# A change to a kernel

A Trainium2 kernel in raw Bass. Each change is traced through the code before it is run; then its result is given, and at the end why.

## The inputs

From the reference program:

~~~python
D_MODEL = 1024
BATCH = 1
SEQ = 256
DEPTH = 1
DEC_BATCH = 1
DEC_SEQ = 1024
PAST_LEN = 128
N_META = 16
D_MIX = D_MODEL
HG_WIDTH = D_MIX // 2
HG_HEADS = 4
HG_HEAD_DIM = HG_WIDTH // HG_HEADS
CONV_WIDTH = D_MIX - HG_WIDTH
CONV_KERNEL = 31
CONV_PAD = (CONV_KERNEL - 1) // 2
CHUNK = 32
META_PAD = (-N_META) % CHUNK
D_FF = 2816
FFN_RES = 0.5
Z_WIDTH = 5 * HG_WIDTH + 2 * CONV_WIDTH
RMS_EPS = 1e-6
LN_EPS = 1e-5
kernel_name = 'hymba_hgrn2_conformer_encoder'
_drawn_inputs = setup_inputs
def setup_inputs(seed: int = 0) -> dict:
    key = jax.random.key(seed)
    ks = jax.random.split(key, 24)
    f32 = jnp.float32
    def nrm(k, shape, scale):
        return jax.random.normal(k, shape, f32) * scale
    def gain(k, shape):
        return 1.0 + 0.02 * jax.random.normal(k, shape, f32)
    return {
        'x_prompt': nrm(ks[0], (BATCH, SEQ, D_MODEL), 1.0),
        'x_sample': nrm(ks[1], (DEC_BATCH, DEC_SEQ, D_MODEL), 1.0),
        'meta_tokens': nrm(ks[2], (N_META, D_MODEL), 1.0),
        'ffn1_norm': gain(ks[3], (DEPTH, D_MODEL)),
        'ffn1_w_gate': nrm(ks[4], (DEPTH, D_MODEL, D_FF), D_MODEL ** -0.5),
        'ffn1_w_up': nrm(ks[5], (DEPTH, D_MODEL, D_FF), D_MODEL ** -0.5),
        'ffn1_w_down': nrm(ks[6], (DEPTH, D_FF, D_MODEL), D_FF ** -0.5),
        'mix_norm': gain(ks[7], (DEPTH, D_MODEL)),
        'w_in': nrm(ks[8], (DEPTH, D_MODEL, Z_WIDTH), D_MODEL ** -0.5),
        'lb_logits': nrm(ks[9], (DEPTH + 1, 2, HG_WIDTH), 0.5),
        'hg_norm': gain(ks[10], (DEPTH, HG_WIDTH)),
        'conv_w': nrm(ks[11], (DEPTH, CONV_KERNEL, CONV_WIDTH), CONV_KERNEL ** -0.5),
        'conv_b': nrm(ks[12], (DEPTH, CONV_WIDTH), 0.02),
        'conv_ln_g': gain(ks[13], (DEPTH, CONV_WIDTH)),
        'conv_ln_b': nrm(ks[14], (DEPTH, CONV_WIDTH), 0.02),
        'w_out': nrm(ks[15], (DEPTH, D_MIX, D_MODEL), D_MIX ** -0.5),
        'ffn2_norm': gain(ks[16], (DEPTH, D_MODEL)),
        'ffn2_w_gate': nrm(ks[17], (DEPTH, D_MODEL, D_FF), D_MODEL ** -0.5),
        'ffn2_w_up': nrm(ks[18], (DEPTH, D_MODEL, D_FF), D_MODEL ** -0.5),
        'ffn2_w_down': nrm(ks[19], (DEPTH, D_FF, D_MODEL), D_FF ** -0.5),
        'final_norm': gain(ks[20], (D_MODEL,)),
    }
def setup_inputs(seed=0):
    import zlib
    import numpy as np
    out = dict(_drawn_inputs(seed))
    spreads = {}
    factors = {'ffn1_norm': 6.535,
     'mix_norm': 4.339,
     'lb_logits': 3.378,
     'hg_norm': 23.09,
     'conv_b': 33.768,
     'conv_ln_g': 200.0,
     'conv_ln_b': 200.0,
     'ffn2_norm': 22.413,
     'final_norm': 25.639}
    for name, (base, spread) in spreads.items():
        noise = np.random.default_rng([zlib.crc32(name.encode()), seed]).standard_normal(out[name].shape)
        drawn = base * np.exp(spread * noise) if base else spread * noise
        out[name] = __import__('jax').numpy.asarray(drawn.astype(out[name].dtype))
    for name, factor in factors.items():
        out[name] = (out[name] * factor).astype(out[name].dtype)
    return out
~~~

## The kernel

This version passes the check below. Parts that the changes do not touch are left out, as marked.

~~~python
from contextlib import ExitStack, contextmanager
import numpy as np
import concourse.bass as bass
from concourse import mybir
F32 = mybir.dt.float32
F32R = mybir.dt.float32r
U8 = mybir.dt.uint8
ACT = mybir.ActivationFunctionType
ALU = mybir.AluOpType
P = 128
META = 16
PROMPT = 256
SAMPLE = 1024
T = META + PROMPT + SAMPLE
DATA = PROMPT + SAMPLE
# ... lines 16 to 20 left out
W = 512
HEADS = 4
NCH = DATA // P
PCH = PROMPT // P
LEVELS = (1, 2, 4, 8, 16, 32, 64)
# ... lines 26 to 28 left out
LN_EPS = 1e-5
BUF = T * 4
GLU_LEN = META + PROMPT + PAD + META + SAMPLE + PAD
GLU_B = (GLU_LEN * 4 + 31) // 32 * 32
COUT_LEN = PROMPT + PAD + META + SAMPLE
# ... lines 34 to 37 left out
COL_PIECES = [(0, 512), (512, 1024), (1024, DATA)]
# ... lines 39 to 48 left out
for _name, _n in ([("v", len(V_PIECES)), ("diag", 3)] + [(h, 3) for h in LEVELS]
# ... lines 50 to 55 left out
REC_BASE = (3, 4)
PE_FIRST = [2, 2, 2, 2, 2, 2, 2, 2, 2, 2, 2, 2, 2, 2]
TAPS_BEFORE = {0: 2, 1: 2, 2: 2, 3: 2}
TAPS_NOW = {4: 3, 5: 2, 6: 2, 7: 3, 8: 2, 9: 2, 10: 3, 11: 2, 12: 2, 13: 2}
# ... lines 60 to 66 stand in the diff
    return 0 if c == PCH else c
class Count:
    def __init__(self):
        self.fixed, self.i, self.per = 0, None, 0
    def now(self, more=0):
        return self.fixed + more if self.i is None else self.i * self.per + (self.fixed + more)
    def add(self, n=1):
# ... lines 74 to 87 left out
def encoder(nc, x_prompt, x_sample, meta_tokens, ffn1_norm, ffn1_w_gate, ffn1_w_up, ffn1_w_down, mix_norm,
# ... lines 89 to 91 left out
    with ctx:
# ... lines 93 to 117 left out
        T1, T2 = at("T1", [T], F32, o_t1), at("T2", [T], F32, o_t2)
        XT = at("XT", [NCH, D], F32, o_hid)
        XM = at("XM", [D], F32, o_r)
        STG = at("STG", [P], F32, o_xl)
        CWS = at("CWS", [W], F32, o_xl + 512)
# ... lines 123 to 128 stand in the diff
        YB = at("YB", [HEADS, T], F32, o_xl)
        CR = at("CR", [4, T], F32, o_xl + HEADS * BUF)
        CSQ = at("CSQ", [4, T], F32, o_xh + HEADS * BUF)
        SQ0 = at("SQ0", [NCH, D], F32, o_xh)
# ... lines 133 to 135 left out
        for n, shape, dt, size in (("ident", [P], F32, 4), ("ones", [P], F32, 4), ("masks", [len(LEVELS), P], U8, 1),
                                   ("VM", [P], F32, 4), ("COL", [NVEC], F32, 4), ("CWT", [4, TAPS], F32, 4),
                                   ("LB", [8], F32, 4), ("OLB", [8], F32, 4), ("LBM", [8], F32, 4),
                                   ("FL", [2, NCH], F32, 4), ("RS", [NCH + 1], F32, 4), ("RH", [NCH], F32, 4)):
            small[n] = at(n, shape, dt, take(int(np.prod(shape)) * size))
        ident, ones, masks, VM, COL, CWT, LB, OLB, LBM, FL, RS, RH = (small[n] for n in (
            "ident", "ones", "masks", "VM", "COL", "CWT", "LB", "OLB", "LBM", "FL", "RS", "RH"))
        PS = ctx.enter_context(nc.psum_tensor("PS", [P, 4096], F32))
        SET = [PS[:, 0:1536], PS[:, 1536:3072]]
# ... lines 145 to 148 left out
        def sem(name):
            return ctx.enter_context(nc.semaphore(name))
        raw_loaded = [sem(f"raw_loaded{s}") for s in range(RING)]
        split_hi = [sem(f"split_hi{s}") for s in range(RING)]
        split_lo = [sem(f"split_lo{s}") for s in range(RING)]
        t_full = [sem(f"t_full{s}") for s in range(2)]
        t_free = [sem(f"t_free{s}") for s in range(2)]
        c_full = [sem(f"c_full{s}") for s in range(2)]
        c_free = [sem(f"c_free{s}") for s in range(2)]
        x_loaded = [sem(f"x_loaded{t}") for t in range(NCH + 1)]
        const_loaded, cw_loaded, masks_loaded = sem("const_loaded"), sem("cw_loaded"), sem("masks_loaded")
        ones_set, lb_exp, lb_step, pad_set = (sem(n) for n in (
            "ones_set", "lb_exp", "lb_step", "pad_set"))
        sq_ready, acc_ready, xh_ready, xl_ready, rms_ready, r_ready = (sem(n) for n in (
            "sq_ready", "acc_ready", "xh_ready", "xl_ready", "rms_ready", "r_ready"))
        rows_ready, ms_ready, diag_ready = sem("rows_ready"), sem("ms_ready"), sem("diag_ready")
        hms_ready, hdiag_ready = sem("hms_ready"), sem("hdiag_ready")
        silu_ready, prod_ready, hid_hi, hid_lo = (sem(n) for n in ("silu_ready", "prod_ready", "hid_hi", "hid_lo"))
        h_saved, y_saved, c_saved, c_back, y_back = (sem(n) for n in ("h_saved", "y_saved", "c_saved", "c_back", "y_back"))
        h_back = [sem(f"h_back{n}") for n in range(KD)]
        (glu_sig, glu_ready, conv_ready, q_sig, q_ready, f_sig, kf_raw, kf_ready, f_ready, fb_sig, kb_raw, kb_ready,
         fb_ready, g_sig, bks_ready, osq_ready, orms_ready, ors_ready, yn_ready, y_ready) = (sem(n) for n in (
             "glu_sig", "glu_ready", "conv_ready", "q_sig", "q_ready", "f_sig", "kf_raw", "kf_ready", "f_ready",
             "fb_sig", "kb_raw", "kb_ready", "fb_ready", "g_sig", "bks_ready", "osq_ready", "orms_ready",
             "ors_ready", "yn_ready", "y_ready"))
# ... lines 174 to 182 stand in the diff
        HEAD_SLOTS = [0, 1, 2, 0, 1, 2, 1]
        FFN_UNITS = 6 * GROUPS
        OUT_SLOTS = [n % RING for n in range(KD)]
        RESIDUAL = {n: H[:, n, META:T] for n in (0, 1, 2, 6, 7)}
        RESIDUAL.update({3: R[:, META:T], 4: GLU[:, 0:DATA], 5: COUT[:, 0:DATA]})
        FFN1_S0, FFN2_S0 = 0, KD % RING
        def ffn_counts(uses, tiles=None):
            return [(u, 4) for u in uses] + [(t, 12) for t in tiles or []]
        def head_counts(uses, tiles=None):
# ... lines 192 to 194 left out
        def _(sp):
            for t in range(NCH):
                src = x_prompt[0, t * P:(t + 1) * P, :] if t < PCH else x_sample[0, (t - PCH) * P:(t - PCH + 1) * P, :]
                sp.dma_start(XT[:, t, :], src).then_inc(x_loaded[t], 16)
            uses = [Count() for _ in range(RING)]
            def load(s, src, dst):
                sp.wait_ge(split_hi[s], uses[s].now())
                sp.wait_ge(split_lo[s], uses[s].now())
                sp.sem_inc(sp_passed, 1)
                sp.dma_start(dst(WR[:, s, :]), src).then_inc(raw_loaded[s], 16)
# ... lines 205 to 207 left out
            def ffn(w_gate, w_up, w_down, s0):
# ... lines 209 to 215 left out
                def down(j):
                    rows = w_down[0].rearrange("(g c p) n -> g p c n", c=2, p=P)
                    for half in range(2):
                        src = rows[bass.ds(j, 1), :, :, half * 512:(half + 1) * 512].rearrange("g p c n -> (g p) c n")
# ... lines 220 to 242 left out
            for t in range(NCH):
                sp.wait_ge(xo_ready[t % 2], t // 2 + 1)
                dst = y_prompt[0, t * P:(t + 1) * P, :] if t < PCH else y_sample[0, (t - PCH) * P:(t - PCH + 1) * P, :]
                sp.dma_start(dst, XO[:, t, :]).then_inc(out_stored, 16)
            sp.wait_ge(out_stored, 16 * NCH)
        @block.gpsimd
        def _(pool):
            pool.memset(ones[:], 1.0).then_inc(ones_set, 1)
            pool.sem_inc(sc_free, 1)
            pool.dma_start(ident[:], ident_d).then_inc(const_loaded, 16)
            for row, src in ((G_FFN1, ffn1_norm), (G_MIX, mix_norm), (G_FFN2, ffn2_norm),
                             (HGN, hg_norm), (CB, conv_b), (LNG, conv_ln_g), (LNB, conv_ln_b)):
                n = src.shape[1] // P
                pool.dma_start(STG[row:row + n, :], src.rearrange("a (k p) -> (a k) p", p=P)).then_inc(const_loaded, 16)
# ... lines 257 to 264 left out
            def save_c(i):
                pool.wait_ge(conv_ready, i + 1)
                pool.sem_inc(pool_passed, 1)
# ... lines 268 to 271 left out
            def save_y(i):
                pool.wait_ge(y_ready, i + 1)
                pool.sem_inc(pool_passed, 1)
# ... lines 275 to 277 left out
                pool.sem_inc(sc_free, 1)
            with pool.Fori(0, EARLY) as i:
# ... lines 280 to 282 left out
            pool.wait_ge(c_saved, 32 * EARLY)
            for n in range(EARLY):
                pool.dma_start(YB[:, n, META:T], ysave[n]).then_inc(y_back, 16)
            for n in range(EARLY):
                pool.dma_start(CR[:, n, META:T], csave[n]).then_inc(c_back, 16)
            def residual_back(n):
                pool.dma_start(RESIDUAL[n], hsave[n][:, META:T]).then_inc(h_back[n], 16)
# ... lines 290 to 299 stand in the diff
        @block.tensor
        def _(pe):
            uses = [Count() for _ in range(RING)]
            tiles = [Count(), Count()]
            def claim(s):
                pe.wait_ge(t_free[s], tiles[s].now())
                tiles[s].add()
            def unit(s):
                pe.wait_ge(split_lo[s], uses[s].now(1))
# ... lines 309 to 316 left out
            def columns_in(count0):
                for t in range(-1, NCH):
# ... lines 319 to 327 left out
                    mm.then_inc(t_full[s], 1)
            pieces = [Count(), Count()]
            def small_piece(b):
                pe.wait_ge(c_free[b], pieces[b].now(1))
                pieces[b].add()
                return CB_[b]
            def row_sums(n, lo):
                pe.wait_ge(acc_ready, (KD - 1) * n)
                bank = small_piece(0)
                for c in ([] if lo else ["meta"]) + list(range(NCH)):
                    a, b = chunk_cols(c)
                    col = NCH if c == "meta" else c
# ... lines 340 to 372 left out
            def ffn(lo, s0, xnorm, hid0):
# ... lines 374 to 383 left out
                def down(even, chunks, after=None):
                    pe.wait_ge(hid_lo, chunks)
                    for half in range(2):
                        slot = nxt()
                        unit(slot)
                        for q in range(4):
# ... lines 390 to 394 left out
                            mm.then_inc(t_full[s], 1)
# ... lines 396 to 405 left out
            def rec(stage, h, chunks_between):
                base = h * (PIECES // 2)
                def piece(name, n):
                    q = STAGE[name] + n
                    pe.wait_ge(c_free[q % 2], base + (REC_BASE[q % 2] + q // 2 + 1))
                    return CB_[q % 2], c_full[q % 2]
# ... lines 412 to 423 left out
                if stage == 0:
                    pe.wait_ge(bks_ready, h + 1)
                    for n, (c0, c1) in enumerate(CHUNK_PIECES):
                        bank, full = piece("diag", n)
                        for c in range(c0, c1):
                            a, b = chunk_cols(c)
                            mm = nc.tensor.matmul(bank[:, (c - c0) * P:(c - c0 + 1) * P], KS[:, a:b], Q[:, a:b],
                                                  start=True, stop=True)
                        mm.then_inc(full, 1)
                    chunks_between(1)
# ... lines 434 to 447 stand in the diff
                                                      start=True, stop=True)
                        mm.then_inc(full, 1)
                if stage == 7:
                    pe.wait_ge(level_up, 7 * h + 7)
                    for name, pieces, A in (("tf", TF_PIECES, AF), ("tb", TB_PIECES, AB)):
                        for n, cs in enumerate(pieces):
                            if (name, n) in (("tf", 2), ("tb", 1)):
                                chunks_between(1)
                            bank, full = piece(name, n)
# ... lines 457 to 509 left out
            nc.tensor.transpose(SET[0][:, 0:NVEC], STG[0:NVEC, :], ident[0:NVEC, 0:NVEC]).then_inc(t_full[0], 1)
# ... lines 511 to 515 left out
            mm.then_inc(t_full[1], 1)
# ... lines 517 to 519 left out
            def head(i, z, r):
                for pos in range(7):
# ... lines 522 to 528 left out
                    for half in range(2):
# ... lines 530 to 541 left out
                        if z and half == 0:
                            claim(s)
                        if r:
                            chunks_between(PE_FIRST[2 * pos + half])
                            rec(2 * pos + half, i - 1, chunks_between)
                        if z and pos == 6 and half == 1:
                            chunks_between(2)
                            rec("v", i, chunks_between)
                        chunks_between(4)
                    if z:
                        ends[0].then_inc(t_full[s], 1)
                    if first:
                        row_sums(1, 0)
# ... lines 555 to 567 stand in the diff
                    mm = nc.tensor.matmul(SET[0][:, a:b], ones[:], T1[:, META + a:META + b], start=True, stop=True)
                mm.then_inc(t_full[0], 1)
            for slot in range(14):
                out = EARLY_OUT.get(slot)
                left = [0, EARLY if out else 0]
                def chunks_between(n):
                    for k in range(left[0], min(left[0] + n, left[1])):
                        if k == 0:
                            claim(out[1])
                        if slot == min(EARLY_OUT):
                            unit(EARLY_SLOTS[k])
                            pe.wait_ge(xl_ready, 2 * KD + k + 1)
                        mm = product(out[1], (EARLY_SLOTS[k], out[0] * P), lambda a, b: XH[:, k, a:b],
                                     lambda a, b: XL[:, k, a:b], blocks(META), k == 0, k == EARLY - 1)
                        if k == EARLY - 1:
                            mm.then_inc(t_full[out[1]], 1)
# ... lines 584 to 601 stand in the diff
            def out_chunks(n, ks):
                for k in ks:
                    mm = product(n % 2, (OUT_SLOTS[n], (k - EARLY) * P), lambda a, b: XH[:, k, a:b],
                                 lambda a, b: XL[:, k, a:b], blocks(META), k == HEADS, k == EARLY)
                if EARLY in ks:
                    mm.then_inc(t_full[n % 2], 1)
            conv_ks = range(HEADS, KD)
            pe.wait_ge(xl_ready, 3 * KD - 1)
            for n in range(2):
                unit(OUT_SLOTS[n])
                claim(n % 2)
# ... lines 613 to 625 left out
        def _(act):
            uses = [Count() for _ in range(RING)]
            tiles = [Count(), Count()]
            def split(s, settled=True, n=1024):
                act.wait_ge(raw_loaded[s], uses[s].now(1) * 16)
                if settled:
                    for b in range(2):
                        act.wait_ge(t_full[b], tiles[b].now())
                nc.scalar.activation(WH[:, s, 0:n], WR[:, s, 0:n], ACT.Copy).then_inc(split_hi[s], 1)
                uses[s].add()
            def roots(n, lo):
# ... lines 637 to 639 left out
                nc.scalar.activation(RS[:, 0:NCH], RS[:, 0:NCH], ACT.Sqrt).then_inc(rms_ready, 1)
# ... lines 641 to 643 left out
            def squared(n, k, lo):
                if k >= 2:
                    act.wait_ge(acc_ready, (KD - 1) * (n - 1) + k - 1)
                nc.scalar.activation((T1 if k else T2)[:, lo:T], H[:, k, lo:T], ACT.Square).then_inc(sq_ready, 1)
# ... lines 648 to 658 left out
            def ffn(lo, s0, hid0, final_norm_, gain, more):
# ... lines 660 to 684 left out
                for half in range(2):
                    if half == 0 or more:
                        split(nxt())
                    for q in range(4):
                        b, k = q % 2, 4 * half + q
                        tiles[b].add()
                        act.wait_ge(t_free[b], tiles[b].now())
# ... lines 692 to 701 left out
            for t in range(-1, NCH):
# ... lines 703 to 705 left out
                else:
                    ins = nc.scalar.activation(SQ0[:, t, :], XT[:, t, :], ACT.Square, accum_out=RS[:, t:t + 1])
                if t == NCH - 1:
                    ins.then_inc(rows_ready, 1)
                s = (t + 1) % 2
                tiles[s].add()
                if s == 1:
                    act.wait_ge(t_full[s], tiles[s].now())
                    nc.scalar.activation(H[:, :, META + t * P:META + (t + 1) * P],
                                         SET[s][:, 0:D].rearrange("p (k n) -> p k n", k=KD), ACT.Copy).then_inc(t_free[s], 1)
            split(FFN1_S0, settled=False)
            act.wait_ge(t_free[0], tiles[0].now())
            act.wait_ge(t_free[1], tiles[1].now())
# ... lines 719 to 722 left out
            def rec(stage, h):
                base = h * (PIECES // 2)
                def piece(name, n):
                    q = STAGE[name] + n
                    act.wait_ge(c_full[q % 2], base + (REC_BASE[q % 2] + q // 2 + 1))
                    return CB_[q % 2], c_free[q % 2]
# ... lines 729 to 732 left out
                if stage == "v":
                    for n, cs in enumerate(V_PIECES):
                        bank, free = piece("v", n)
                        if cs[0] == "meta":
                            nc.scalar.activation(VM[0:META, :], bank[0:META, 0:P], ACT.Copy)
# ... lines 738 to 743 stand in the diff
                            bank, free = piece(name, n)
                            at0 = n * 4 * P
                            if cs[0] == "meta":
                                nc.scalar.activation(dst[0:META, 0:P], bank[0:META, 0:P], ACT.Copy)
                                cs, at0, bank = cs[1:], at0 + P, bank[:, P:512]
                            nc.scalar.activation(dst[:, at0:at0 + len(cs) * P], bank[:, 0:len(cs) * P],
                                                 ACT.Copy).then_inc(free, 1)
                if stage == 9:
                    for n, (c0, c1) in enumerate(CHUNK_PIECES):
                        bank, free = piece("out", n)
                        nc.scalar.activation(BF[:, META + c0 * P:META + c1 * P], bank[:, 0:(c1 - c0) * P],
                                             ACT.Copy).then_inc(free, 1)
                    read_out("out")
                    nc.scalar.activation(SC[:, META:T], BF[:, META:T], ACT.Square).then_inc(osq_ready, 1)
# ... lines 758 to 760 left out
            def head(i, z, r):
                for pos in range(7):
# ... lines 763 to 776 left out
                    if pos in (1, 3, 4, 5, 6):
                        act.wait_ge(t_free[s], tiles[s].now())
                    if pos == 1:
                        nc.scalar.activation(T2[:], T2[:], ACT.Sigmoid).then_inc(glu_sig, 1)
                    if pos == 3:
                        nc.scalar.activation(T2[:, META:T], T1[:, META:T], ACT.Sigmoid).then_inc(q_sig, 1)
# ... lines 783 to 786 left out
                    if pos == 6:
                        nc.scalar.activation(T2[:, META:T], T1[:, META:T], ACT.Sigmoid).then_inc(g_sig, 1)
            def forget(i, lo, A, sig, raw, ready, ld):
                nc.scalar.activation(T2[:, lo:T], T1[:, lo:T], ACT.Sigmoid).then_inc(sig, 1)
                nc.scalar.activation(A[:, lo:T], T1[:, lo:T], ACT.Sigmoid, scale=-1.0).then_inc(raw, 1)
                act.wait_ge(raw, i + 1)
                olb = OLB[:, i + ld:i + ld + 1] if isinstance(i, int) else OLB[:, bass.ds(i + ld, 1)]
                nc.scalar.activation(A[:, lo:T], A[:, lo:T], ACT.Copy, scale=olb).then_inc(ready, 1)
# ... lines 795 to 798 left out
            def hi_part(n, src):
                nc.scalar.activation(XH[:, n, META:T], src, ACT.Copy).then_inc(xh_ready, 1)
            def swish(n):
                if n < 3:
                    act.wait_ge(cn, n + 1)
                else:
                    act.wait_ge(t_free[0], tiles[0].now())
# ... lines 806 to 809 left out
            for slot in range(14):
                if slot == 0:
                    for k in range(1, EARLY):
                        split(EARLY_SLOTS[k])
                    act.wait_ge(y_back, 16 * EARLY)
                    for n in range(EARLY):
# ... lines 816 to 820 left out
                if slot in EARLY_OUT:
                    tiles[EARLY_OUT[slot][1]].add()
                if slot == 3:
                    act.wait_ge(conv_ready, HEADS)
# ... lines 825 to 834 stand in the diff
                            act.wait_ge(t_free[0], tiles[0].now())
                        nc.scalar.activation(CSQ[:, n, META:T], CR[:, n, META:T], ACT.Square).then_inc(csq, 1)
                if slot == 7:
                    act.wait_ge(cms_ready, 1)
                    nc.scalar.activation(RS[:, 0:NCH], RS[:, 0:NCH], ACT.Sqrt).then_inc(croot_ready, 1)
# ... lines 840 to 845 left out
            hi_part(EARLY, YB[:, EARLY, META:T])
            for n in range(KD):
# ... lines 848 to 852 left out
                act.wait_ge(t_free[n % 2], tiles[n % 2].now())
# ... lines 854 to 860 left out
            for t in range(1, NCH, 2):
                if t == 1:
                    act.wait_ge(r_ready, 4)
                    for b in range(2):
                        act.wait_ge(c_free[b], pieces[b].now(1))
                nc.scalar.activation(XO[:, t, :], XO[:, t, :], ACT.Copy, scale=RS[:, t:t + 1]).then_inc(xo_ready[1], 1)
        @block.vector
        def _(dve):
            uses = [Count() for _ in range(RING)]
            tiles = [Count(), Count()]
            tt, stt, ts = nc.vector.tensor_tensor, nc.vector.scalar_tensor_tensor, nc.vector.tensor_scalar
            def split(s, n=1024):
                uses[s].add()
                dve.wait_ge(split_hi[s], uses[s].now())
                tt(WL[:, s, 0:n], WR[:, s, 0:n], WH[:, s, 0:n].bitcast(F32), ALU.subtract).then_inc(split_lo[s], 1)
            def tile(s):
                tiles[s].add()
                dve.wait_ge(t_full[s], tiles[s].now())
# ... lines 879 to 883 left out
            def mean_squares(n, lo):
                if n:
                    src = small_piece(0)
                else:
                    dve.wait_ge(rows_ready, 1)
                    src = RS
# ... lines 890 to 905 left out
            def diagonals(dst, r, ready):
                three = [P, NCH, P]
                tt(dst[:, META:T].rearrange("p (c t) -> p c t", t=P),
                   ident[:].rearrange("p (c t) -> p c t", c=1).broadcast_to(three),
                   r.rearrange("p (c t) -> p c t", t=1).broadcast_to(three), ALU.mult).then_inc(ready, 1)
# ... lines 911 to 1027 left out
            def raise_level(l):
                h = 1 << l
                for d, (A, B) in enumerate(((AF, BF), (AB, BB))):
                    F = decays(l, d)
                    with_meta = d == 0 and 2 * h <= META
                    if d == 0 and h == META:
                        F = F[:, 1:]
                    pairs = F.rearrange("p (n two) -> p n two", two=2)
                    skip = META // (2 * h) if with_meta else 0
                    far, near = (1, 0) if d == 0 else (0, 1)
                    def spread(half, a):
                        v = pairs[:, a:, half:half + 1]
                        return v.broadcast_to([P, v.shape[1], h]) if h > 1 else v
                    a = blocks_of(A, 0 if with_meta else META, h)[:, :, near, :]
                    tt(a, a, spread(far, 0), ALU.mult)
                    b = blocks_of(B, META, h)[:, :, far, :]
                    tt(b, b, spread(near, skip), ALU.mult)
                    up = tt(decays(l + 1, d), pairs[:, :, 0], pairs[:, :, 1], ALU.mult)
                return up
            three = lambda v: v.rearrange("p (c t) -> p c t", t=P)
            def rec(stage, h, taps_between):
                base = h * (PIECES // 2)
                def piece(name, n):
                    q = STAGE[name] + n
                    before = REC_BASE[q % 2] + q // 2
                    dve.wait_ge(c_full[q % 2], base + (before + 1))
                    return CB_[q % 2], c_free[q % 2], base + (before + 2)
                if stage == "v":
                    if not isinstance(h, int):
                        dve.wait_ge(y_ready, h)
                    for ready in (q_ready, f_ready, fb_ready, kf_ready, kb_ready):
                        dve.wait_ge(ready, h + 1)
                    tt(BF[:, META:T], Q[:, META:T], FF[:, META:T], ALU.mult)
                    tt(BB[:, META:T], Q[:, META:T], FB[:, META:T], ALU.mult)
                    tt(KS[:, META:T], AF[:, META:T], AB[:, META:T], ALU.add).then_inc(bks_ready, 1)
                if stage == 0:
                    dve.wait_ge(sc_free, h + 1)
                    taps_between(1)
                    for n, (c0, c1) in enumerate(CHUNK_PIECES):
                        bank, free, _ = piece("diag", n)
# ... lines 1068 to 1073 stand in the diff
                            taps_between(1)
                        bank, free, _ = piece(LEVELS[stage], n)
                        dve.sem_inc(dve_passed, 1)
# ... lines 1077 to 1087 stand in the diff
                    for n, gs in enumerate(G_PIECES):
                        bank, free, freed = piece("g", n)
                        for j, (d, c) in enumerate(gs):
                            g = bank[:, j * P:(j + 1) * P]
                            last = j == len(gs) - 1
                            dve.wait_ge(*prev)
                            if c == "meta" or (d, c) in (("b", PCH - 1), ("b", NCH - 1)):
                                dst = KS[:, 0:P] if d == "f" else AF[:, (c - 1) * P:c * P]
                                ins = nc.vector.tensor_copy(dst, g)
                            elif d == "f":
                                ins = stt(KS[:, (c + 1) * P:(c + 2) * P], KS[:, state_f(c) * P:(state_f(c) + 1) * P],
                                          FL[:, 0, c:c + 1], g, ALU.mult, ALU.add)
                            else:
                                ins = stt(AF[:, (c - 1) * P:c * P], AF[:, c * P:(c + 1) * P], FL[:, 1, c:c + 1], g,
                                          ALU.mult, ALU.add)
                            if last:
                                ins.then_inc(free, 1)
                                prev = (free, freed)
                            else:
                                ins.then_inc(state_step, 1)
                                steps += 1
                                prev = (state_step, h * (len(ALL_G) - len(G_PIECES)) + steps)
                if stage == 10:
                    taps_between(1)
                    bank, free, freed = piece("ss", 0)
                    ts(RH[:], bank[:, 0:NCH], 1.0 / P, RMS_EPS, ALU.mult, ALU.add).then_inc(free, 1)
                    dve.wait_ge(free, freed)
                    dve.sem_inc(hms_ready, 1)
                if stage == 11:
                    taps_between(1)
                    dve.wait_ge(orms_ready, h + 1)
                    nc.vector.reciprocal(RH[:], RH[:]).then_inc(ors_ready, 1)
                    dve.wait_ge(ors_ready, h + 1)
                    diagonals(KS, RH[:], hdiag_ready)
                if stage == 12:
                    taps_between(1)
                    hgn = COL[:, HGN + h:HGN + h + 1] if isinstance(h, int) else COL[:, bass.ds(h + HGN, 1)]
                    for n, (a, b) in enumerate(COL_PIECES):
                        bank, free, freed = piece("rb", n)
                        o = BF[:, META + a:META + b]
                        stt(o, o, hgn, bank[:, 0:b - a], ALU.mult, ALU.mult).then_inc(free, 1)
                    dve.wait_ge(free, freed)
                    y = YB[:, h, META:T] if isinstance(h, int) else SC[:, META:T]
                    tt(y, BF[:, META:T], GS[:, META:T], ALU.mult).then_inc(y_ready, 1)
            def tap(i, j):
                src = GLU[:, 1 + j:1 + j + COUT_LEN]
# ... lines 1134 to 1144 left out
            def evacuate(i, pos, taps_between):
# ... lines 1146 to 1156 left out
                if pos == 1:
# ... lines 1158 to 1162 left out
                    tt(GLU[:, GLU_S + META:GLU_S + META + SAMPLE], T1[:, META + PROMPT:T], T2[:, META + PROMPT:T],
                       ALU.mult).then_inc(glu_ready, 1)
                if pos == 3:
                    dve.wait_ge(q_sig, i + 1)
                    tt(Q[:, lo:T], T1[:, lo:T], T2[:, lo:T], ALU.mult).then_inc(q_ready, 1)
                if pos in (4, 5):
                    sig, F, ready, ld = ((f_sig, FF, f_ready, 0), (fb_sig, FB, fb_ready, HEADS))[pos - 4]
# ... lines 1170 to 1172 left out
                    ts(F[:, lo:T], T2[:, lo:T], olb, lb, ALU.mult, ALU.add).then_inc(ready, 1)
# ... lines 1174 to 1203 left out
            dve.wait_ge(pad_set, 2)
            head(0, "first", False)
            with looped(dve, 1, HEADS, head_counts(uses, tiles)) as i:
                head(i, "z", True)
# ... lines 1208 to 1216 stand in the diff
                def taps_between(n):
                    for _ in range(min(n, stop - at_tap[0])):
                        tap(HEADS - 1, at_tap[0])
# ... lines 1220 to 1227 stand in the diff
                if slot in (0, 1):
                    split(EARLY_SLOTS[slot + 1])
                if slot in (1, 2):
                    for n in ((0,), (1, 2))[slot - 1]:
                        lo_part(n, YB[:, n, META:T], n + 1)
                if slot in EARLY_OUT:
                    n, s = EARLY_OUT[slot]
                    tile(s)
                    dve.wait_ge(h_back[n], 16)
# ... lines 1237 to 1261 stand in the diff
            for b in range(2):
                pieces[b].add(HEADS * PIECES // 2)
            for n in range(2):
                split(OUT_SLOTS[n], LATE * P)
            lo_part(EARLY, YB[:, EARLY, META:T], KD)
            for n in range(KD):
# ... lines 1268 to 1272 left out
                tt(H[:, n, META:T], SET[n % 2][:, 0:DATA], RESIDUAL[n], ALU.add).then_inc(t_free[n % 2], 1)
# ... lines 1274 to 1281 left out
            for t in range(0, NCH, 2):
                if t == 0:
                    for b in range(2):
                        dve.wait_ge(c_free[b], pieces[b].now(1))
                ts(XO[:, t, :], XO[:, t, :], RS[:, t:t + 1], None, ALU.mult).then_inc(xo_ready[0], 1)
# ... lines 1287 to 1307 left out
~~~

## The check

Each version is built for the chip and then run in the instruction-level simulator with its race detector on. The run must end, and the outputs must be finite and agree with the reference within bounds. A version can fail by a data race, a semaphore race, a deadlock, NaN or inf, wrong values, a read of memory that it has not written, or a refusal by the build. The simulator fills memory that was never written with NaN and refuses most reads of bytes that still belong to an earlier tile. The race detector takes semaphore waits and drains, with what follows from them, as order. Queue order serves between TensorE's matmuls and transposes, except in the row-tile case below; on another engine it does not order a compute instruction's write after an earlier compute instruction's read, whatever the distance. It also counts as data races, when nothing orders them, two engines on one PSUM bank and 32-partition quadrant, reads included; two matmuls from different row tiles of one tiling mode into one bank and quadrant; and two Pool instructions in which different Q7 cores both read or both write the same 16 partitions, the cores being counted from each operand's start partition. A wait on an engine's compute instruction covers its earlier compute instructions. Most reads of SBUF or PSUM bytes last written under another tensor's name are refused, padding included.

## Change 1, to the kernel above

~~~diff
--- before.py
+++ after.py
@@ -60,7 +60,7 @@
 assert sum(TAPS_BEFORE.values()) + sum(TAPS_NOW.values()) == TAPS
 EARLY = HEADS - 1
 TAPS_LAST = {0: 3, 1: 3, 2: 2}
-EARLY_OUT = {3: (7, 0), 4: (0, 1), 5: (3, 1), 6: (4, 1), 7: (5, 1), 10: (1, 1), 11: (2, 0), 12: (6, 1)}
+EARLY_OUT = {3: (7, 1), 4: (3, 1), 5: (4, 1), 6: (5, 1), 9: (0, 1), 10: (1, 1), 11: (2, 0), 12: (6, 1)}
 EARLY_SLOTS = [0, 2, 1]
 LATE = KD - EARLY
 def state_f(c):
@@ -123,6 +123,7 @@
         MS = at("MS", [len(LEVELS), P], F32, o_xl + 4096)
         Q, FF, FB, AF, AB, BF, BB, VT = (at(n, [T], F32, o_h + k * BUF)
                                          for k, n in enumerate(("Q", "FF", "FB", "AF", "AB", "BF", "BB", "VT")))
+        MA, MB = FB, Q
         VTOK, GS, SC, KS = (at(n, [T], F32, o_hid + k * BUF) for k, n in enumerate(("VTOK", "GS", "SC", "KS")))
         GLU = at("GLU", [GLU_LEN], F32, o_hid + 4 * BUF)
         COUT = at("COUT", [GLU_LEN], F32, o_hid + 4 * BUF + GLU_B)
@@ -174,9 +175,10 @@
         sc_free = sem("sc_free")
         sp_passed, dve_passed, pool_passed = sem("sp_passed"), sem("dve_passed"), sem("pool_passed")
         level_up, tap_done, state_step = sem("level_up"), sem("tap_done"), sem("state_step")
+        merged = sem("merged")
         conv_taken, cxc, csq, cn, cact = (sem(n) for n in ("conv_taken", "cxc", "csq", "cn", "cact"))
-        cmean_ready, cdiag_ready, cms_ready, croot_ready = (sem(n) for n in (
-            "cmean_ready", "cdiag_ready", "cms_ready", "croot_ready"))
+        cvar_step, cdiag_ready, cms_ready, croot_ready, cinv_ready = (sem(n) for n in (
+            "cvar_step", "cdiag_ready", "cms_ready", "croot_ready", "cinv_ready"))
         fin_ready, out_stored = sem("fin_ready"), sem("out_stored")
         xo_ready = [sem("xo_ready0"), sem("xo_ready1")]
         block = ctx.enter_context(nc.Block())
@@ -290,10 +292,11 @@
             residual_back(3)
             pool.wait_ge(level_up, 7 * EARLY + 1)
             residual_back(7)
-            residual_back(0)
             pool.wait_ge(conv_taken, 1)
             residual_back(4)
             residual_back(5)
+            pool.wait_ge(cms_ready, 1)
+            residual_back(0)
             pool.wait_ge(osq_ready, HEADS)
             for n in (1, 2, 6):
                 residual_back(n)
@@ -434,14 +437,18 @@
                 if stage in range(len(LEVELS)):
                     hh = LEVELS[stage]
                     if stage:
-                        pe.wait_ge(level_up, 7 * h + stage)
+                        pe.wait_ge(merged, (len(LEVELS) - 1) * h + stage)
                     for n, (c0, c1) in enumerate(CHUNK_PIECES):
                         if n == 2:
                             chunks_between(1)
                         bank, full = piece(hh, n)
                         for c in range(c0, c1):
                             a, b = chunk_cols(c)
-                            out = bank[:, (c - c0) * P:(c - c0 + 1) * P].rearrange("p (n two h) -> p n two h", two=2, h=hh)
+                            out = bank[:, (c - c0) * P:(c - c0 + 1) * P]
+                            if stage:
+                                mm = nc.tensor.matmul(out, MA[:, a:b], MB[:, a:b], start=True, stop=True)
+                                continue
+                            out = out.rearrange("p (n two h) -> p n two h", two=2, h=hh)
                             for A, B, half in ((AF, BF, 1), (AB, BB, 0)):
                                 rhs = B[:, a:b].rearrange("p (n two h) -> p n two h", two=2, h=hh)
                                 mm = nc.tensor.matmul(out[:, :, half, :], A[:, a:b], rhs[:, :, half, :],
@@ -555,13 +562,18 @@
             head(0, "first", False)
             with looped(pe, 1, HEADS, head_counts(uses, tiles)) as i:
                 head(i, "z", True)
-            def channel_sums(src):
-                claim(0)
+            def channel_sums(ns):
+                for n in ns:
+                    for a, b in COL_PIECES:
+                        mm = nc.tensor.matmul(SET[0][:, a:b], ones[:], CR[:, n, META + a:META + b], start=n == 0, stop=n == 3)
+                return mm
+            def square_sums(ns):
                 for c in range(NCH):
                     a, b = chunk_cols(c)
-                    for n in range(4):
-                        mm = nc.tensor.matmul(SET[0][:, c:c + 1], src[:, n, a:b], ones[:, 0:1], start=n == 0, stop=n == 3)
-                mm.then_inc(t_full[0], 1)
+                    for n in ns:
+                        col = n * NCH + c
+                        mm = nc.tensor.matmul(SET[0][:, col:col + 1], CSQ[:, n, a:b], ones[:, 0:1], start=True, stop=True)
+                return mm
             def spread_c():
                 claim(0)
                 for a, b in COL_PIECES:
@@ -584,18 +596,22 @@
                     left[0] = min(left[0] + n, left[1])
                 rec(slot, HEADS - 1, chunks_between)
                 chunks_between(EARLY)
+                if slot == 2:
+                    pe.wait_ge(c_back, 16 * EARLY)
+                    claim(0)
+                    channel_sums(range(EARLY))
                 if slot == 4:
-                    pe.wait_ge(c_back, 16 * EARLY)
                     pe.wait_ge(conv_taken, 1)
-                    channel_sums(CR)
-                if slot == 5:
-                    pe.wait_ge(cdiag_ready, 1)
-                    spread_c()
+                    channel_sums([EARLY]).then_inc(t_full[0], 1)
+                if slot == 6:
+                    claim(0)
+                    pe.wait_ge(csq, 2)
+                    square_sums((0, 1))
                 if slot == 7:
                     pe.wait_ge(csq, 4)
-                    channel_sums(CSQ)
+                    square_sums((2, 3)).then_inc(t_full[0], 1)
                 if slot == 8:
-                    pe.wait_ge(cdiag_ready, 2)
+                    pe.wait_ge(cdiag_ready, 1)
                     spread_c()
             for b in range(2):
                 pieces[b].add(HEADS * PIECES // 2)
@@ -738,6 +754,17 @@
                             cs, bank = cs[1:], bank[:, P:512]
                         nc.scalar.activation(VTOK[:, cs[0] * P:(cs[-1] + 1) * P], bank[:, 0:len(cs) * P],
                                              ACT.Copy).then_inc(free, 1)
+                if stage in range(len(LEVELS) - 1):
+                    act.wait_ge(level_up, 7 * h + (stage + 1))
+                    if stage:
+                        for n in (1, 2):
+                            piece(LEVELS[stage], n)
+                    hh = LEVELS[stage + 1]
+                    for dst, src, half in ((MA, AF, 0), (MB, BB, 0), (MB, BF, 1), (MA, AB, 1)):
+                        to, of = (v[:, META:T].rearrange("p (n two h) -> p n two h", two=2, h=hh)[:, :, half, :]
+                                  for v in (dst, src))
+                        ins = nc.scalar.activation(to, of, ACT.Copy)
+                    ins.then_inc(merged, 1)
                 if stage == 7:
                     for name, pieces, dst in (("tf", TF_PIECES, FF), ("tb", TB_PIECES, FB)):
                         for n, cs in enumerate(pieces):
@@ -825,10 +852,10 @@
                     nc.scalar.activation(CR[:, 3, META:META + PROMPT], COUT[:, 0:PROMPT], ACT.Copy)
                     nc.scalar.activation(CR[:, 3, META + PROMPT:T], COUT[:, COUT_LEN - SAMPLE:COUT_LEN],
                                          ACT.Copy).then_inc(conv_taken, 1)
-                if slot in (4, 5, 7, 8):
+                if slot in (4, 7, 8):
                     tiles[0].add()
-                if slot == 6:
-                    for n in range(4):
+                if slot in (4, 5):
+                    for n in ((0, 1), (2, 3))[slot - 4]:
                         if n < 3:
                             act.wait_ge(cxc, n + 1)
                         else:
@@ -1068,6 +1095,10 @@
                         tt(three(SC[:, META + c0 * P:META + c1 * P]), three(bank[:, 0:(c1 - c0) * P]),
                            ident[:].rearrange("p (c t) -> p c t", c=1).broadcast_to([P, c1 - c0, P]),
                            ALU.mult).then_inc(free, 1)
+                raise_first = stage in range(1, len(LEVELS)) and isinstance(h, int)
+                if raise_first:
+                    dve.wait_ge(merged, (len(LEVELS) - 1) * h + stage)
+                    raise_level(stage).then_inc(level_up, 1)
                 if stage in range(len(LEVELS)):
                     for n, (c0, c1) in enumerate(CHUNK_PIECES):
                         if n == 2:
@@ -1077,11 +1108,12 @@
                         nc.vector.copy_predicated(three(SC[:, META + c0 * P:META + c1 * P]),
                                                   masks[:, stage:stage + 1, :].broadcast_to([P, c1 - c0, P]),
                                                   three(bank[:, 0:(c1 - c0) * P])).then_inc(free, 1)
-                    if stage:
-                        dve.wait_ge(level_up, 7 * h + stage)
-                    else:
-                        dve.wait_ge(bks_ready, h + 1)
-                    raise_level(stage).then_inc(level_up, 1)
+                    if not raise_first:
+                        if stage:
+                            dve.wait_ge(level_up, 7 * h + stage)
+                        else:
+                            dve.wait_ge(bks_ready, h + 1)
+                        raise_level(stage).then_inc(level_up, 1)
                 if stage == 8:
                     prev = (level_up, 7 * h + 7)
                     steps = 0
@@ -1208,9 +1240,13 @@
             def lo_part(n, src, count):
                 dve.wait_ge(xh_ready, 2 * KD + count)
                 tt(XL[:, n, META:T], src, XH[:, n, META:T].bitcast(F32), ALU.subtract).then_inc(xl_ready, 1)
-            def by_token(op, ns, ready):
+            def less_mean(ns):
                 for n in ns:
-                    tt(CR[:, n, META:T], CR[:, n, META:T], SET[0][:, 0:DATA], op).then_inc(ready if n < 3 else t_free[0], 1)
+                    stt(CR[:, n, META:T], SET[0][:, 0:DATA], -1.0 / W, CR[:, n, META:T], ALU.mult, ALU.add)\
+                        .then_inc(cxc if n < 3 else t_free[0], 1)
+            def over_deviation(ns):
+                for n in ns:
+                    tt(CR[:, n, META:T], CR[:, n, META:T], SET[0][:, 0:DATA], ALU.mult).then_inc(cn if n < 3 else t_free[0], 1)
             at_tap = [sum(TAPS_NOW.values())]
             for slot in range(14):
                 stop = at_tap[0] + TAPS_LAST.get(slot, 0)
@@ -1220,8 +1256,8 @@
                         at_tap[0] += 1
                 if slot == 8:
                     dve.wait_ge(croot_ready, 1)
-                    nc.vector.reciprocal(RS[:, 0:NCH], RS[:, 0:NCH]).then_inc(cmean_ready, 1)
-                    dve.wait_ge(cmean_ready, 2)
+                    nc.vector.reciprocal(RS[:, 0:NCH], RS[:, 0:NCH]).then_inc(cinv_ready, 1)
+                    dve.wait_ge(cinv_ready, 1)
                     diagonals(T1, RS[:, 0:NCH], cdiag_ready)
                 rec(slot, HEADS - 1, taps_between)
                 taps_between(TAPS)
@@ -1237,25 +1273,23 @@
                     tt(RESIDUAL[n], SET[s][:, 0:DATA], RESIDUAL[n], ALU.add).then_inc(t_free[s], 1)
                 if slot == 4:
                     tile(0)
-                    ts(RS[:, 0:NCH], SET[0][:, 0:NCH], 1.0 / W, None, ALU.mult).then_inc(t_free[0], 1)
-                    dve.wait_ge(t_free[0], tiles[0].now())
-                    dve.sem_inc(cmean_ready, 1)
-                    diagonals(T1, RS[:, 0:NCH], cdiag_ready)
+                    less_mean((0, 1))
                 if slot == 5:
-                    tile(0)
-                    by_token(ALU.subtract, (0, 1), cxc)
-                if slot == 6:
-                    by_token(ALU.subtract, (2, 3), cxc)
+                    less_mean((2, 3))
                 if slot == 7:
                     tile(0)
-                    ts(RS[:, 0:NCH], SET[0][:, 0:NCH], 1.0 / W, LN_EPS, ALU.mult, ALU.add).then_inc(t_free[0], 1)
+                    ts(RS[:, 0:NCH], SET[0][:, 0:NCH], 1.0 / W, LN_EPS, ALU.mult, ALU.add).then_inc(cvar_step, 1)
+                    for n in range(1, 4):
+                        dve.wait_ge(cvar_step, n)
+                        stt(RS[:, 0:NCH], SET[0][:, n * NCH:(n + 1) * NCH], 1.0 / W, RS[:, 0:NCH], ALU.mult, ALU.add)\
+                            .then_inc(cvar_step if n < 3 else t_free[0], 1)
                     dve.wait_ge(t_free[0], tiles[0].now())
                     dve.sem_inc(cms_ready, 1)
                 if slot == 8:
                     tile(0)
-                    by_token(ALU.mult, (0, 1), cn)
+                    over_deviation((0, 1))
                 if slot == 9:
-                    by_token(ALU.mult, (2, 3), cn)
+                    over_deviation((2, 3))
                 if slot in (10, 11):
                     for n in ((0, 1), (2, 3))[slot - 10]:
                         lo_part(HEADS + n, CR[:, n, META:T], EARLY + n + 1)
~~~

### Trace

1. The hunks in order.
- `EARLY_OUT`: n=7 moves to `SET[1]`, 3/4/5 move to slots 4/5/6, n=0 to slot 9.
- `MA, MB = FB, Q`: aliases under the same tensor names.
- New semaphores `merged`, `cvar_step`, `cinv_ready`; `cmean_ready` goes.
- Pool: `residual_back(0)` (writes `H[:,0]`, the bytes of `Q`) now follows `cms_ready`.
- PE `rec`: stages 1..6 wait on `merged` and run one matmul `MA`×`MB` per chunk.
- PE: new `channel_sums(ns)` and `square_sums(ns)` into `SET[0]`, claims at slots 2, 6, 8, 11.
- ACT `rec`: stages 0..5 copy halves of `AF`, `BB`, `BF`, `AB` into `MA`, `MB`.
- ACT tail: `tiles[0].add()` at 4, 7, 8; squares at 4, 5.
- DVE `rec`: `raise_first` for integer `h`; otherwise the raise stays last.
- DVE tail: `less_mean`, `over_deviation`, variance summed via `cvar_step`.

2. Values of the merged matmul. The old code put `AF`ᵀ`BF` in output columns of half 1 and `AB`ᵀ`BB` in half 0. The new `MB` holds `BB` in half 0 and `BF` in half 1, which matches. `MA` holds `AF` in half 0 and `AB` in half 1. A forward score at this level pairs a query in half 1 with a key in half 0, so `AF` is needed on half-0 rows and `AB` on half-1 rows. The other products are dropped if `masks` keeps only cross-half entries; the mask contents are left out. The copies cover `META:T`, 1280 columns, divisible by 2·hh up to 128.

3. Counts on `merged`. ACT adds 6 per head (stages 0..5). PE stage s waits 6h+s: h=0, s=1 gives 1; h=3, s=6 gives 24. Both agree with the increments. `h` is `i - 1` in the loop (an expression, h=0..2) and the integer 3 in the tail, so `raise_first` holds only for h=3.

4. ACT write of `MA`/`MB` against earlier readers.
- DVE "v" reads `Q`, `FB` before `bks_ready`; `level_up` 7h+1 is a later DVE instruction and covers it.
- PE "diag" reads `Q`. DVE stage 0 waits `c_full` for the diag and level-1 pieces before its raise, so `level_up` 7h+1 covers PE.
- For stage ≥1 ACT waits `piece(LEVELS[stage], n)` for n=1,2; the wait on piece 2 covers all of PE's reads at that stage.
These write-after-read hazards close.

5. ACT reads of `AF`, `BB`, `BF`, `AB` against DVE's next raise. ACT stage s-1 waits `level_up` ≥ 7h+s, then reads level-s values. DVE `raise_level(s)` rewrites those buffers in place. Is it held until the copies finish?
- h=3: `dve.wait_ge(merged, 18+s)` precedes the raise. Closed.
- h<3: DVE first waits `c_full` on level-s pieces. PE issued those after `merged` ≥ 6h+s, which is ACT's last copy and covers the earlier three. Closed through PE.

6. Same-engine order on DVE for `raise_first`. The dropped wait `level_up` ≥ 7h+stage is implied: `merged` 18+s came from ACT after it waited `level_up` ≥ 21+s. `level_up` still rises by 7 per head; in the tail raise s gives 22+s, ending at 28.

7. PE stage 7. It waits `level_up` ≥ 7h+7 and reads `AF`, `AB`. ACT stage 7 writes `FF` and `FB` (= `MA`) after `c_full` of the tf/tb pieces, which are PE instructions later than the level-64 matmuls, so the wait covers PE's last read of `MA`. ACT's own stage-5 write of `MA` is ordered through `merged` → PE → `c_full`. With `raise_first`, `level_up` 28 no longer implies DVE's level-64 `copy_predicated`. PE's next bank use still waits `c_free` in `piece`. The PE read of `SC` (later stage) is left out; DVE stage-8 increments come after the predicated copies and would cover them where waited.

8. The next head's projections write `Q` and `FB` while `rec(i-1)` runs in `head(i)`. Slot number is 2·pos+half. DVE writes `Q` at pos 3 and `FB` at pos 5. Is `Q` (= `MB`) still in use at pos 3? Stage 6 is pos 3, half 0, and PE reads `MB` there. ACT writes `MB` for the last time at stage 5 (pos 2, half 1). On PE, `t_full[s]` for pos 3 is attached to `ends[0]`, issued among the product chunks; the placement of `evacuate` in DVE's `head` is left out. If DVE runs `rec(6)` before `evacuate(i,3)`, its `c_full` waits cover PE's reads. In the old code stage 6 did not read `Q`, so nothing printed guarantees that order. With `PE_FIRST` 2, `rec(6)` is issued in half 0 while half 1 still has chunks, so the final product chunk follows stage 6 on PE. `q_sig` follows `t_free`, which follows `t_full` of that finished tile, so the `Q` write is behind PE's stage-6 reads, provided `ends[0]` is that last chunk.

9. `SET[0]` counting in the tail. PE claims at slot 2 (`t_full` at 4), 6 (`t_full` at 7), 8, 11. DVE `tile(0)` at 4, 7, 8, 11; `t_free[0]` at 5, 7, 9, 11. ACT adds at 4, 7, 8, 11. Four each. PE `claim(0)` at slot 6 waits DVE slot 5, which needs PE only up to slot 5; no cycle. ACT slot 4 waits `cxc` 1, 2 from DVE slot 4, whose raise needs `merged` 22 from ACT stage 3; ACT slot 5 waits `t_free[0]` from DVE slot 5, needing `merged` 23 from ACT stage 4 and PE slot 5. None depends on ACT's squares of its own slot.

10. Accumulation groups. `channel_sums` uses three banks of `SET[0]`, `start` at n=0 per bank, n=3 added at slot 4. No other matmul touches `SET[0]` between, since n=7 moved to `SET[1]`. The Trainium skill, "PSUM — Partial Sum Buffer", states that a first matmul clears bits over its own bank only, so the groups are independent. `square_sums` uses single matmuls into columns 0..39; data survive the clears. DVE reads only after `t_full[0]`, and ACT does not read these banks here.

11. `CSQ` lies at `o_xh + HEADS*BUF`, beyond `XH[:,0:3]` read by early products. `less_mean` writes `CR` after `tile(0)`, covering PE's reads; `c_back` and `conv_taken` follow through PE. `stt` has one PSUM tensor input. `RS` steps are chained by `cvar_step` 1..3, then `cms_ready`, `croot_ready`, `cinv_ready`. `diagonals(T1…)` occurs once, matching `cdiag_ready` 1.

12. Residual DMAs. `residual_back(0)` overwrites `Q` bytes after `cms_ready` (DVE slot 7), after DVE's stage-6 `c_full` waits. Closed. n=0 is consumed at slot 9. n=4 at slot 5 needs `conv_taken` from ACT slot 3. n=7 and 3 come early as before. `MA` is `H[:,2]`, returned only after `osq_ready`.

13. Weighing. No printed line gives a certain fault. The riskiest new access is DVE's `raise_level` rewriting `AF`…`BB` while ACT copies them, closed by `dve.wait_ge(merged, …)` for h=3 and by `pe.wait_ge(merged, …)` plus `c_full` in the loop. The `Q` write at pos 3 rests partly on omitted lines. The forecast is a pass, with a data race the likeliest alternative.

Verdict before the run: it passes the check (chance of passing: 66 in 100).

### Result

The version passed the check.

## Why change 1 passed

A near version failed with a data race:

~~~text
RaceCondition: Single-core race (core 0)
WRITE(FB_67) without proper synchronization with prior op READ(FB_67) which is PE instruction #7450, but this WRITE is only synchronized with PE instructions through #7449.
Prior Instruction I-3610 :  PE Matmult wait:S[c_free1]>=75 out=[dt.float32@PS_set+3584:[[4096, 128], [1, 128]]] in=[dt.float32@Q_65_set+16:[[1296, 128], [1, 128]], dt.float32@FB_67_set+16:[[1296, 128], [1, 128]]] start_tensor_calc=True stop_tensor_calc=True tile_size=(128, 128) tile_position=(0, 0) 
[cut]
~~~

From that version to this one:

~~~diff
--- before.py
+++ after.py
@@ -178,6 +178,6 @@
         merged = sem("merged")
         conv_taken, cxc, csq, cn, cact = (sem(n) for n in ("conv_taken", "cxc", "csq", "cn", "cact"))
-        cinv_ready, cdiag_ready, cms_ready, croot_ready = (sem(n) for n in (
-            "cinv_ready", "cdiag_ready", "cms_ready", "croot_ready"))
+        cvar_step, cdiag_ready, cms_ready, croot_ready, cinv_ready = (sem(n) for n in (
+            "cvar_step", "cdiag_ready", "cms_ready", "croot_ready", "cinv_ready"))
         fin_ready, out_stored = sem("fin_ready"), sem("out_stored")
         xo_ready = [sem("xo_ready0"), sem("xo_ready1")]
@@ -572,5 +572,6 @@
                     a, b = chunk_cols(c)
                     for n in ns:
-                        mm = nc.tensor.matmul(SET[0][:, c:c + 1], CSQ[:, n, a:b], ones[:, 0:1], start=n == 0, stop=n == 3)
+                        col = n * NCH + c
+                        mm = nc.tensor.matmul(SET[0][:, col:col + 1], CSQ[:, n, a:b], ones[:, 0:1], start=True, stop=True)
                 return mm
             def spread_c():
@@ -756,4 +757,7 @@
                 if stage in range(len(LEVELS) - 1):
                     act.wait_ge(level_up, 7 * h + (stage + 1))
+                    if stage:
+                        for n in (1, 2):
+                            piece(LEVELS[stage], n)
                     hh = LEVELS[stage + 1]
                     for dst, src, half in ((MA, AF, 0), (MB, BB, 0), (MB, BF, 1), (MA, AB, 1)):
@@ -1275,5 +1279,9 @@
                 if slot == 7:
                     tile(0)
-                    ts(RS[:, 0:NCH], SET[0][:, 0:NCH], 1.0 / W, LN_EPS, ALU.mult, ALU.add).then_inc(t_free[0], 1)
+                    ts(RS[:, 0:NCH], SET[0][:, 0:NCH], 1.0 / W, LN_EPS, ALU.mult, ALU.add).then_inc(cvar_step, 1)
+                    for n in range(1, 4):
+                        dve.wait_ge(cvar_step, n)
+                        stt(RS[:, 0:NCH], SET[0][:, n * NCH:(n + 1) * NCH], 1.0 / W, RS[:, 0:NCH], ALU.mult, ALU.add)\
+                            .then_inc(cvar_step if n < 3 else t_free[0], 1)
                     dve.wait_ge(t_free[0], tiles[0].now())
                     dve.sem_inc(cms_ready, 1)
~~~

The riskiest place is the reuse of `FB` and `Q` as `MA`, `MB`: ACT refills them for the next level while PE may still be multiplying the current one. The message states the rule: a write must be synchronized with the earlier read on another engine. It names a PE matmul reading `Q_65` and `FB_67`; the message as cut does not print the writer, but the only lines of the diff that bear on `FB` are the waits placed before ACT's copies, of which the first, `(MA, AF, 0)`, writes `FB`.

The near version had only `act.wait_ge(level_up, 7 * h + (stage + 1))` before the copies. Inside the loop DVE raises after its `c_full` waits on all three pieces, so that wait covers PE. In the tail, `raise_first` moves the raise ahead of those waits, so at h=3 `level_up` covers none of the stage's matmuls, only those of the stage before; the matmul in the message reads from offset 16 (`META`), the first data chunk. In `c_free1>=75`, taking off the 4 of `REC_BASE[1]` and the `+ 1` leaves `base + q // 2` = 70; `PIECES` and `V_PIECES` are left out, so the count alone does not fix the head.

This version adds `if stage: for n in (1, 2): piece(LEVELS[stage], n)`. ACT then waits on `c_full` for both banks, and piece 2's increment sits on the stage's last matmul, covering the earlier ones. The kernel before the change had no ACT write of `FB` or `Q` at these stages. On a chip (not run) the unguarded copy could change operands mid-matmul.

The trace in hindsight. Step 4 decided it: it named ACT's wait on `piece(LEVELS[stage], n)` for n=1,2 as covering PE's reads, the line the near version lacked. It did not say that `raise_first` is what makes that wait necessary, and step 13 ranked DVE's raise against ACT's copies as riskier. Steps 2 (mask contents), 7 (PE's read of `SC`) and 8 (`ends[0]`, placement of `evacuate`) rested on left-out lines; the pass settles these three for the simulator: values agree and no race is reported on `SC` or on the `Q` write at pos 3.

To carry over. When a semaphore increment is moved ahead of the waits that used to precede it, as `raise_first` does with `level_up`, recheck every waiter that relied on what it implied. A writer of a reused matmul operand then needs another wait that covers the last matmul that reads it, directly or through another engine.
